# A change to a kernel

A Trainium2 kernel in raw Bass. Each change is traced through the code before it is run; then its result is given, and at the end why.

## The inputs

From the reference program:

~~~python
D_MODEL = 1024
BATCH = 1
SEQ = 256
DEPTH = 2
GRID_W = 64
CTX_LEN = 256
N_EVEN = (DEPTH + 1) // 2
N_ODD = DEPTH // 2
EPS = 1e-6
ROPE_HEAD_DIM = 64
ROPE_FREQS = ROPE_HEAD_DIM // 4
ROPE_BASE = 10000.0
SC_WIDTH = D_MODEL // 2
DA_HEADS = 4
DA_HEAD_DIM = ROPE_HEAD_DIM
DA_V_DIM = 2 * DA_HEAD_DIM
DA_QK_WIDTH = DA_HEADS * 2 * DA_HEAD_DIM
DA_WIDTH = DA_HEADS * DA_V_DIM
Q_BLOCK = 128
EVEN_SPLITS = (SC_WIDTH, 2 * SC_WIDTH, 3 * SC_WIDTH, 3 * SC_WIDTH + DA_QK_WIDTH, 3 * SC_WIDTH + 2 * DA_QK_WIDTH)
EVEN_IN = 3 * SC_WIDTH + 2 * DA_QK_WIDTH + DA_WIDTH
EVEN_OUT = SC_WIDTH + DA_WIDTH
POOL_WINDOWS = (2, 4, 8, 16)
POOL_RADII = tuple(w // 2 for w in POOL_WINDOWS)
POOL_GROUPS = 4
POOL_WIDTH = D_MODEL // 2
POOL_GROUP_DIM = POOL_WIDTH // POOL_GROUPS
RET_HEADS = 4
RET_QK_DIM = ROPE_HEAD_DIM
RET_V_DIM = 2 * RET_QK_DIM
RET_QK_WIDTH = RET_HEADS * RET_QK_DIM
RET_WIDTH = RET_HEADS * RET_V_DIM
RET_CHUNK = 128
ODD_OUT = POOL_WIDTH + RET_WIDTH
TOP_K = 4
def setup_inputs(seed=0):
    out = dict(first_inputs(seed))
    for name, value in second_inputs(seed + 1).items():
        if name != "x":
            out[name + "_2"] = value
    return out
def setup_inputs(seed=0):
    import zlib
    import numpy as np
    out = dict(_drawn_inputs(seed))
    spreads = {}
    factors = {'da_q_norm': 5.52,
     'da_k_norm': 4.811,
     'da_lq1': 7.666,
     'da_lk1': 8.0,
     'da_lq2': 6.449,
     'da_lk2': 8.0,
     'da_subln_g': 2.728,
     'pool_scale': 3.641,
     'ret_gn_g': 6.269,
     'ffn_conv_b': 8.0,
     'g_post_mix_2': 2.937,
     'attn_norm_w_2': 2.945,
     'hgrn_lb_2': 3.703,
     'hgrn_norm_w_2': 6.402,
     'g_post_ffn_2': 4.393,
     'b_router_2': 4.231,
     'b_gu_2': 8.0,
     'b_down_2': 8.0}
    for name, (base, spread) in spreads.items():
        noise = np.random.default_rng([zlib.crc32(name.encode()), seed]).standard_normal(out[name].shape)
        drawn = base * np.exp(spread * noise) if base else spread * noise
        out[name] = __import__('jax').numpy.asarray(drawn.astype(out[name].dtype))
    for name, factor in factors.items():
        out[name] = (out[name] * factor).astype(out[name].dtype)
    return out
~~~

## The kernel

This version passes the check below. Parts that the changes do not touch are left out, as marked.

~~~python
from contextlib import ExitStack
import numpy as np
import concourse.bass as bass
from concourse import mybir
ALU = mybir.AluOpType
ACT = mybir.ActivationFunctionType
AX = mybir.AxisListType
F32 = mybir.dt.float32
I32 = mybir.dt.int32
P = 128
D = 1024
DC = D // P
S = 256
T2 = 512
FFN = 2816
FC = FFN // P
# ... lines 17 to 19 left out
CAP = 64
MAXB = S * 4 // CAP + NE
RING = 12
NARROW = 7
SLOT = 2048
GUC = 8
# ... lines 26 to 37 left out
def offsets(spec):
    at, out = 0, {}
# ... lines 40 to 43 left out
VOFF, NV = offsets(VEC)
TOFF, NT = offsets(TAB)
# ... lines 46 to 81 left out
def program(nc, xin, vec, tab, late, brouter, mod_w, ev_w_in, ev_w_out, od_w_in, od_w_out, pool_w,
            ffn_w_up, ffn_w_down, w_ada, w_in2, w_out2, w_router, w_gu, w_down, out):
    with ExitStack() as ctx:
        def sb(name, shape, dt=F32):
            return ctx.enter_context(nc.sbuf_tensor(name, shape, dt))
        def sem(name):
            return ctx.enter_context(nc.semaphore(name))
        wring = sb("wring", [P, RING, SLOT])
        xT = sb("xT", [P, DC, T2])
        hT = sb("hT", [P, DC, T2])
        big = sb("big", [P, 24, T2])
# ... lines 93 to 95 left out
        modv = sb("modv", [P, 3, 48, 2])
# ... lines 97 to 104 left out
        bank = [ctx.enter_context(nc.psum_tensor(f"bank{i}", [P, 512], F32)) for i in range(8)]
        def V(name, a=0, b=None):
            at, n = VOFF[name]
# ... lines 108 to 110 left out
        def C(name, a=0, b=None):
            at, n = TOFF[name]
            return tabs[:, at + a:at + (n if b is None else b)]
        ident, ones, bd64, rotm = C("ident"), C("ones", 0, P), C("bd64"), C("rot")
        def late_row(i):
            return xT[:, i, S:T2]
# ... lines 117 to 128 left out
        bank_free = [sem(f"bank_free{i}") for i in range(8)]
        w_full = [sem(f"w_full{i}") for i in range(RING)]
        w_used = sem("w_used")
        names = {}
        def G(name):
            if name not in names:
                names[name] = sem(name)
            return names[name]
        turn = {}
        turns = [0] * 8
# ... lines 139 to 152 stand in the diff
            return bank[b]
        def freed(eng, key):
            b, n = turn[key]
            eng.wait_ge(bank_free[b], n + 1)
        def release(ins, key):
            ins.then_inc(bank_free[turn[key][0]], 1)
        block = ctx.enter_context(nc.Block())
        def colsrc(w, c0, n=256, k0=0, k1=8):
            return (w[128 * k0:128 * k1, c0:c0 + n].rearrange("(k p) n -> p k n", p=P), (k1 - k0) * n)
# ... lines 162 to 234 left out
        LP = GL[:, 0:S]
        pgain = sm[:, 112:120]
        NPAIR = FC
        HSUM = [wring[:, NARROW + i // 2, 1024 * (i % 2):1024 * (i % 2) + 1024].rearrange("p (k s) -> p k s", k=4)
                for i in range(4)]
# ... lines 240 to 245 stand in the diff
            for name in ("first", "b22", "t2", "t1", "b21", "t3", "t4"):
                who = i - 1 if name == "b22" else i
                if 0 <= who < NPAIR:
                    order += 1
                    PRODUCTS[who, name] = order
        def pair_banks(i):
            return [bank[4 * (i % 2) + x][:, 0:S] for x in range(4)]
        PAIR_SLOT = {}
        MOE = {}
        MOD_U = (3, 5, 9, 13, 15)
        FILL = {4 + 6 * pr + 2 * i + j: (part, 2 * pr + j) for pr in range(2) for i, part in enumerate((1, 2, 0))
# ... lines 257 to 260 left out
        def _(pe):
            pending = [0]
            def mm(o, l, r, start, stop, inc=None):
                ins = pe.matmul(o, l, r, start=start, stop=stop, skip_group_check=True)
                if inc is not None:
                    ins.then_inc(inc, 1)
                elif pending[0]:
                    ins.then_inc(w_used, 1)
                    pending[0] -= 1
                return ins
            def claim(key, b=None):
                if b is None:
                    b = ringbank[0] % 4
                    ringbank[0] += 1
                turn[key] = (b, turns[b])
                if turns[b]:
                    pe.wait_ge(bank_free[b], turns[b])
                turns[b] += 1
# ... lines 279 to 291 stand in the diff
                    mm(bk[:, 0:s.shape[-1]], mat, s, i == 0, last, fl if last else None)
# ... lines 293 to 299 stand in the diff
            def hwait(n, c):
                if DC * n + c + 1 > seen[0]:
                    seen[0] = DC * n + c + 1
                    pe.wait_ge(G("h_ready"), seen[0])
            def modulation(m, part):
                w = (mod_w[0], mod_w[1], w_ada[0])[m].rearrange("(p t) n -> p t n", t=8)
                bk, fl = claim(("mr", m, part), 7)
                for s in range(4):
                    ws = slot((w[:, 2 * s:2 * s + 2, D * part:D * part + D], 2048)).rearrange("p (k n) -> p k n", k=2)
                    for k in range(2):
                        t = 2 * s + k
                        for g in range(4):
                            mm(bk[32 * g:32 * g + 32, 0:256], cs[:, t, :], ws[:, k, 256 * g:256 * g + 256],
                               t == 0, t == 7, fl if t == 7 and g == 3 else None)
                    done()
            def turn_rows(m, part):
                freed(pe, ("mr", m, part))
                bk, fl = claim(("mod", m, part), 6 if m == 0 else 7)
# ... lines 318 to 320 left out
            def project(keys, src, n, T, wait=True, first=0, tok0=0):
                ws = slot(src).rearrange("p (k n) -> p k n", k=8)
                for cc, key in enumerate(keys):
                    bk, fl = claim(key)
                    for k in range(DC):
                        if wait:
                            hwait(n, k)
                        mm(bk[:, 0:T], ws[:, k, P * cc:P * cc + P], hT[:, k, tok0:tok0 + T],
                           k == 0, k == DC - 1, fl if k == DC - 1 else None)
                done()
            def project_rows(tag, w, c0, n, tiles, cols=range(2)):
                for s in cols:
                    ws = slot(colsrc(w, c0 + 256 * s)).rearrange("p (k n) -> p k n", k=8)
                    for tt in tiles:
                        bk, fl = claim((tag, s, tt))
                        for k in range(DC):
                            hwait(n, k)
                            mm(bk[:, 0:256], hT[:, k, P * tt:P * tt + P], ws[:, k, :],
                               k == 0, k == DC - 1, fl if k == DC - 1 else None)
                    done()
            def contract(tag, w, srcs, T, waits, behind=None):
                ng = (len(srcs) + 7) // 8
                for pair in range(4):
                    b2 = [claim((tag, 2 * pair + cc)) for cc in range(2)]
                    for g in range(ng):
                        k0, k1 = 8 * g, min(8 * g + 8, len(srcs))
                        ws = slot(colsrc(w, 256 * pair, 256, k0, k1)).rearrange("p (k n) -> p k n", n=256)
                        for cc in range(2):
                            for k in range(k0, k1):
                                if pair == 0 and cc == 0:
                                    waits(k)
                                last = k == len(srcs) - 1
                                mm(b2[cc][0][:, 0:T], ws[:, k - k0, P * cc:P * cc + P], srcs[k],
                                   k == 0, last, b2[cc][1] if last else None)
                                if behind and pair == 0 and cc == 0 and k == 3:
                                    behind()
                        done()
            def ffn(l, T):
                n = 1 + 2 * l
                norm(n)
                for jj in range(FC // 2):
                    project([("fa", l, 2 * jj + i) for i in range(2)], colsrc(ffn_w_up[l], 256 * jj), n, T)
                    project([("fb", l, 2 * jj + i) for i in range(2)], colsrc(ffn_w_up[l], FFN + 256 * jj), n, T)
                    if jj == 0:
                        turn_rows(*IN_NORM[n])
                contract(("dn", l), ffn_w_down[l], [big[:, j, 0:T] for j in range(FC)], T,
# ... lines 367 to 375 stand in the diff
                        mm(o, mats[k], movs[k], start and k == 0, k == 3, G("st_prod") if k == 3 else None)
                def weights(ws, kh, nh):
                    return [ws[:, 4 * kh + k, P * nh:P * nh + P] for k in range(4)]
                def sums(i, t):
                    return [WSUM[i % 2][:, t, k, :] for k in range(4)]
                def moving(kh, th):
                    return [hT[:, 4 * kh + k, S * th:S * th + S] for k in range(4)]
                def hsum(x):
                    return [HSUM[x][:, k, :] for k in range(4)]
                def late():
                    last_product(NPAIR - 1)
                def last_product(i):
                    pe.wait_ge(G("st_c22"), i + 1)
                    product(i, "b22", pair_banks(i)[2], weights(own[i], 1, 1), hsum(3))
# ... lines 390 to 395 stand in the diff
                        pe.wait_ge(G("st_out"), i - 1)
                        pe.wait_ge(G("st_c11"), i - 1)
                    if i == 0:
                        for k in range(4):
                            hwait(1, k)
                    product(i, "first", x0, weights(own[i], 0, 0), moving(0, 0), True)
# ... lines 402 to 408 left out
                    product(i, "t2", x1, sums(i, 1), hsum(1), True)
                    product(i, "t1", y0, sums(i, 0), hsum(0), True)
                    pe.wait_ge(G("st_p1"), i + 1)
                    product(i, "b21", x0, weights(own[i], 1, 0), moving(1, 0))
                    pe.wait_ge(G("st_u2"), i + 1)
                    if i == 0:
# ... lines 415 to 428 stand in the diff
            modulation(0, 0)
            turn_rows(0, 0)
            modulation(0, 1)
            turn_rows(0, 1)
            bk, fl = claim("lam")
            pe.wait_ge(G("lam_prod"), 1)
            mm(bk[:, 0:2], ones[0:64, :], sm[0:64, 0:2], True, True, fl)
            win = ev_w_in[0]
            def qk_stat(c):
                freed(pe, ("qk", c))
                stat(("qks", c), bd64, [tmp[:, c % 2, :]], lambda i: None)
            def qk_rot(c):
                pe.wait_ge(G("qk_norm"), c + 1)
                bk, fl = claim(("rot", c), 4 + c % 2)
                mm(bk[:, 0:S], rotm, big[:, c, 0:S], True, True, fl)
            for c2 in range(4):
                project([("qk", 2 * c2), ("qk", 2 * c2 + 1)], colsrc(win, 1536 + 256 * c2), 0, T2)
# ... lines 446 to 457 left out
            def scores(u):
                h, qt = UNITS[u]
                pe.wait_ge(G("qk_rope"), 4 + h + 1)
                k0 = 0 if qt < 2 else S
# ... lines 462 to 481 left out
            def fill(u, held):
                ws = held.rearrange("p (k n) -> p k n", k=8)
                if u < 4:
                    bk, fl = claim(("v0", 1, u))
                    for k in range(DC):
                        mm(bk[:, 0:256], hT[:, k, P * u:P * u + P], ws[:, k, :], k == 0, k == DC - 1,
                           fl if k == DC - 1 else None)
                else:
                    part, j = FILL[u]
                    bk, fl = claim(("g", part, j))
                    for k in range(DC):
                        mm(bk[:, :], ws[:, k, P * (j % 2):P * (j % 2) + P], hT[:, k, :], k == 0, k == DC - 1,
                           fl if k == DC - 1 else None)
            for u in range(len(UNITS) + 2):
                if u < len(UNITS):
                    scores(u)
                    if u == 0:
                        held = slot(colsrc(win, 2560 + 256))
                    elif u >= 4 and u % 2 == 0:
                        part, j = FILL[u]
                        held = slot(colsrc(win, 512 * part + P * j))
                    fill(u, held)
                    if u == 3 or (u >= 4 and u % 2):
                        done()
                if u in MOD_U:
                    modulation(1, MOD_U.index(u))
                if u - 1 in MOD_U:
                    turn_rows(1, MOD_U.index(u - 1))
                if 1 <= u <= len(UNITS):
                    turn_p(u - 1)
                if u >= 2:
# ... lines 513 to 520 stand in the diff
            turn_rows(*IN_NORM[1])
            norm(2)
            win = od_w_in[0]
            project([("rk", 0), ("rk", 1)], colsrc(win, 768), 2, T2)
            turn_rows(*IN_NORM[2])
            project([("rq", 0), ("rq", 1)], colsrc(win, 512), 2, S)
            project_rows("v1", win, 1024, 2, range(4))
            for i in range(4):
                key = ("rk", i) if i < 2 else ("rq", i - 2)
                freed(pe, key)
                bk, fl = claim(("rrot", i))
                mm(bk[:, 0:S], rotm, RK[i][:, 0:S] if i < 2 else RQ[i - 2], True, True, fl)
            def ret_scores(u):
# ... lines 534 to 536 left out
                bk, fl = claim(("ra", u), 4 + u % 2)
                for i in range(2):
                    kt = 2 * pr + i
                    mm(bk[:, S * i:S * i + S], RK[h // 2][q0:q0 + 64, P * kt:P * kt + P],
                       RQ[h // 2][q0:q0 + 64, :], i == 0, i == 1, fl if i == 1 else None)
            def ret_out(h):
                bk, fl = claim(("ro", h))
                for kt in range(4):
                    u = 2 * h + kt // 2
                    freed(pe, ("ra", u))
                    mm(bk[:, 0:S], RV[kt][:, P * h:P * h + P], tmp[:, u % 4, S * (kt % 2):S * (kt % 2) + S],
# ... lines 548 to 566 left out
            ws = slot((pool_w[0].rearrange("g c d -> c g d"), 512))
# ... lines 568 to 605 left out
            def a_pv(pair):
# ... lines 607 to 610 left out
                for i in range(len(hs)):
                    for kt in range(qt + 1):
                        for u, (bk, fl) in zip(pair, bks):
                            h = A2[u][1][i]
                            q0 = 64 * (h % 2)
                            at = P * (i * (qt + 1) + kt)
                            last = i == len(hs) - 1 and kt == qt
# ... lines 618 to 680 left out
            contract("wo2", w_out2[0], CAT2, S, lambda k: pe.wait_ge(G("cat2"), k + 1))
# ... lines 682 to 739 left out
            def wslot(s, e):
                i, uses, last = places[base + s]
                pe.wait_ge(w_full[i], e * 16 + 16 * (uses + 1))
# ... lines 743 to 749 left out
            def kchunk(x, k):
                at = P * (k % 4) + CAP * (k // 4)
                return x[:, at:at + CAP]
            def gather(sels, inc):
                pe.wait_ge(G("m_sel"), sels)
                for tt in range(2):
                    for i in range(2):
                        last = tt == 1 and i == 1
# ... lines 758 to 767 left out
            def gate_up(ts, e, first=None):
                for t in ts:
                    ws = wslot(t, e)
# ... lines 771 to 779 left out
            def down(e):
                for s in range(4):
                    ws = wslot(GUC + s, e).rearrange("p (j n) -> p j n", j=2)
                    for j in range(2):
                        k = 2 * s + j
                        for i in range(2):
                            last = j == 1 and i == 1
# ... lines 787 to 795 left out
            for b in range(4, 8):
                pe.wait_ge(bank_free[b], turns[b])
# ... lines 798 to 848 left out
        def _(act):
            chain = [0]
            def link(ins):
                chain[0] += 1
                ins.then_inc(G("act_chain"), 1)
                act.wait_ge(G("act_chain"), chain[0])
            def A(o, i, f, **kw):
                return act.activation(o, i, f, **kw)
# ... lines 857 to 864 left out
            def norm_root(n, ready):
# ... lines 866 to 868 left out
                for c in range(DC):
                    ready(c)
                    A(hT[:, c, 0:T], xT[:, c, 0:T], ACT.Square).then_inc(G("x_squared"), 1)
                rstd(("stat", n), tmp[:, 0, 0:T], D, T).then_inc(G("rstd"), 1)
# ... lines 873 to 883 left out
            def norm(n, ready):
                norm_root(n, ready)
                norm_affine(n)
# ... lines 887 to 897 left out
            def ffn_seven():
                for i in range(NPAIR + 1):
                    if i < NPAIR:
                        act.wait_ge(G("st_prod"), PRODUCTS[i, "first"])
                        if i >= 2:
                            act.wait_ge(G("st_c22"), i - 1)
                        A(PART[i % 2][0], pair_banks(i)[0], ACT.Copy).then_inc(G("st_p1"), 1)
                    jj = (i - 1) // 2
                    if i % 2:
                        act.wait_ge(G("st_out"), i)
                        act.wait_ge(G("st_c11"), i)
                        for c in range(2):
                            j = 2 * jj + c
                            if j >= 4:
                                act.wait_ge(G("st_act"), j - 3)
                            A(tmp[:, j % 4, :], COUT[0][:, c, :], ACT.Identity, scale=V1("fcw_0", FC + j),
                              bias=V1("fcb_0", j)).then_inc(G("ffn_mid"), 1)
                    if i < NPAIR:
                        act.wait_ge(G("st_prod"), PRODUCTS[i, "b21"])
                        if i >= 2:
                            if i % 2:
                                act.wait_ge(G("st_act"), 2 * jj)
                            else:
                                act.wait_ge(G("st_conv"), i // 2)
                        A(COUT[i % 2][:, 0, 0:S], pair_banks(i)[0], ACT.Copy).then_inc(G("st_c11"), 1)
                    if i % 2:
# ... lines 924 to 929 stand in the diff
                if i >= 2:
                    full(act, ("mod", *MOD_ORDER[i - 2]))
                release(A(rows[:, part % 2, :], bk[:, 0:256], ACT.Copy), ("mr", m, part))
            act.dma_start(vecs[:, :], vec).then_inc(G("vecs_in"), 16)
            act.dma_start(tabs[:, :], tab).then_inc(G("tabs_in"), 16)
# ... lines 935 to 952 left out
            for c in range(8):
# ... lines 954 to 956 left out
                A(big[:, c, :], bk[:, :], ACT.Copy)
# ... lines 958 to 978 left out
            def copy_pt(u):
# ... lines 980 to 984 left out
                release(A(tmp[:, 4 + u % 2, 0:w], bk[:, 0:w], ACT.Copy), ("pt", u))
            def copy_o(u):
                h, qt = UNITS[u]
                bk = full(act, ("o", u))
                release(A(Oh(h)[:, P * qt:P * qt + P], bk[:, 0:P], ACT.Copy), ("o", u))
            def copy_c(j):
                bk = full(act, ("g", 1, j))
                release(A(big[:, 20 + j, :], bk[:, :], ACT.Copy), ("g", 1, j))
# ... lines 993 to 1005 left out
            freed(act, ("o", len(UNITS) - 1))
            full(act, ("g", 0, 3))
            for h in range(4):
                A(hT[:, h, :], Oh(h), ACT.Square).then_inc(G("o_squared"), 1)
            for h in range(4):
# ... lines 1011 to 1017 stand in the diff
            def decay(h):
                if h:
                    act.wait_ge(G("rd_done"), h)
                else:
                    act.wait_ge(G("dist"), 1)
# ... lines 1023 to 1025 left out
            for i in range(2):
                bk = full(act, ("rk", i))
                release(A(RK[i], bk[:, :], ACT.Copy), ("rk", i))
            decay(1)
            for i in range(2):
                bk = full(act, ("rq", i))
                release(A(RQ[i], bk[:, 0:S], ACT.Copy, scale=0.125), ("rq", i))
            decay(2)
            for s in range(2):
                for tt in range(4):
                    bk = full(act, ("v1", s, tt))
                    release(A(RV[tt][:, 256 * s:256 * s + 256], bk[:, 0:256], ACT.Copy), ("v1", s, tt))
# ... lines 1038 to 1042 left out
            for g in range(4):
                bk = full(act, ("rp", g))
                release(A(RCAT[g], bk[:, 0:S], ACT.Copy), ("rp", g))
# ... lines 1046 to 1164 left out
            norm(5, lambda c: act.wait_ge(G("x_mixed"), c + 1))
# ... lines 1166 to 1178 left out
            def take_rows_x(n):
                act.wait_ge(G("m_rows"), n)
                A(XS, bank[7][:, :], ACT.Copy).then_inc(G("m_rows_out"), 1)
# ... lines 1182 to 1184 left out
            def take_act(n):
                act.wait_ge(G("m_at"), n)
                A(AC, bank[6][:, :], ACT.Copy).then_inc(G("m_ac"), 1)
            def take_g(n):
                act.wait_ge(G("m_gt"), n)
                A(SGT, bank[7][:, 0:S], ACT.Copy).then_inc(G("m_sgt"), 1)
# ... lines 1191 to 1204 left out
            for c in range(DC):
                A(hT[:, c, 0:S], bank[c // 2][:, S * (c % 2):S * (c % 2) + S], ACT.Square).then_inc(G("fin_sq"), 1)
# ... lines 1207 to 1210 left out
        def _(dve):
            chain = [0]
            v = dve
            def link(ins):
                chain[0] += 1
                ins.then_inc(G("dve_chain"), 1)
                dve.wait_ge(G("dve_chain"), chain[0])
            def TT(o, a, b, op):
                return v.tensor_tensor(o, a, b, op)
            def TS(o, a, s1, s2, op0, op1=None):
                return v.tensor_scalar(o, a, s1, s2, op0, op1) if op1 is not None else v.tensor_scalar(o, a, s1, None, op0)
            def STT(o, a, s1, b, op0, op1):
                return v.scalar_tensor_tensor(o, a, s1, b, op0, op1)
            MUL, ADD, SUB = ALU.mult, ALU.add, ALU.subtract
            def modulation(m, part):
                w = 2 if m < 2 else 1
                key = ("mod", m, part)
# ... lines 1228 to 1239 left out
            def norm(n):
                T = NORM[n][2]
                dve.wait_ge(G("rstd"), n + 1)
                for c in range(DC):
                    TT(hT[:, c, 0:T], xT[:, c, 0:T], tmp[:, 0, 0:T], MUL).then_inc(G("x_scaled"), 1)
            def residual(tag, m, part, T):
                for c in range(DC):
                    bk = full(dve, (tag, c))
                    for hf in range(T // S):
                        ins = STT(xT[:, c, S * hf:S * hf + S], bk[:, S * hf:S * hf + S],
                                  modv[:, m, 8 * part + c, hf:hf + 1], xT[:, c, S * hf:S * hf + S], MUL, ADD)
                    release(ins, (tag, c))
            def seg(ap, T):
                return ap[:, 0:T].rearrange("p (g s) -> p g s", s=S)
            def ffn(l, T):
                for j in range(FC):
                    t = seg(tmp[:, j % 4, :], T)
                    bk = seg(full(dve, ("fa", l, j)), T)
                    dve.wait_ge(G("ffn_mid"), FC * l + j + 1)
                    link(STT(t[:, :, 1:S], bk[:, :, 0:S - 1], V1(f"fcw_{l}", j), t[:, :, 1:S], MUL, ADD))
                    release(STT(t[:, :, 0:S - 1], bk[:, :, 1:S], V1(f"fcw_{l}", 2 * FC + j), t[:, :, 0:S - 1],
                                MUL, ADD), ("fa", l, j))
                    if j % 2:
                        for i in (j - 1, j):
                            bk = full(dve, ("fb", l, i))
                            dve.wait_ge(G("ffn_silu"), FC * l + i + 1)
                            release(TT(big[:, i, 0:T], tmp[:, i % 4, 0:T], bk[:, 0:T], MUL), ("fb", l, i))
                    if j == 1:
# ... lines 1268 to 1273 stand in the diff
                    b11, b12, b21, b22 = ws[:, 0:4, 0:P], ws[:, 0:4, P:], ws[:, 4:8, 0:P], ws[:, 4:8, P:]
                    t1, t2, t3, t4 = (WSUM[i % 2][:, t] for t in range(4))
                    dve.wait_ge(w_full[at], 16 * (uses + 1))
                    if i >= 2:
                        dve.wait_ge(G("st_prod"), PRODUCTS[i - 2, "t4"])
                    link(TT(t1, b12, b11, SUB))
                    link(TT(t2, b22, t1, SUB))
                    TT(t3, b22, b12, SUB)
                    TT(t4, t2, b21, SUB).then_inc(G("st_wsum"), 1)
                def hidden_sums():
                    for k in range(4):
                        dve.wait_ge(G("h_ready"), DC + 5 + k)
                        link(TT(HSUM[0][:, k, :], hT[:, k, S:T2], hT[:, 4 + k, S:T2], ADD))
                        ins = TT(HSUM[1][:, k, :], HSUM[0][:, k, :], hT[:, k, 0:S], SUB)
                    ins.then_inc(G("st_hsum"), 1)
                    TT(HSUM[2], hT[:, 0:4, 0:S], hT[:, 0:4, S:T2], SUB).then_inc(G("st_hsum"), 1)
                    dve.wait_ge(G("st_hsum"), 1)
                    TT(HSUM[3], hT[:, 4:8, 0:S], HSUM[1], SUB).then_inc(G("st_hsum"), 1)
                def u2(i):
                    p1, q2, q3 = PART[i % 2]
                    dve.wait_ge(G("st_p1"), i + 1)
                    dve.wait_ge(G("st_prod"), PRODUCTS[i, "t2"])
                    TT(q2, pair_banks(i)[1], p1, ADD).then_inc(G("st_u2"), 1)
                def lower(i):
                    x0, x1, y0, y1 = pair_banks(i)
                    p1, q2, q3 = PART[i % 2]
                    dve.wait_ge(G("st_prod"), PRODUCTS[i, "t3"])
                    link(TT(q3, x1, p1, ADD))
                    TT(COUT[i % 2][:, 1, S:T2], y0, q3, ADD).then_inc(G("st_c22"), 1)
                    dve.wait_ge(G("st_prod"), PRODUCTS[i, "t4"])
                    TT(COUT[i % 2][:, 0, S:T2], q3, y1, SUB)
                def upper(i):
                    dve.wait_ge(G("st_prod"), PRODUCTS[i, "b22"])
                    TT(COUT[i % 2][:, 1, 0:S], pair_banks(i)[2], PART[i % 2][1], ADD).then_inc(G("st_out"), 1)
                def convolve(jj):
                    for c in range(2):
                        j = 2 * jj + c
                        t, co = seg(tmp[:, j % 4, :], T2), seg(COUT[0][:, c, :], T2)
                        dve.wait_ge(G("ffn_mid"), j + 1)
                        link(STT(t[:, :, 1:S], co[:, :, 0:S - 1], V1("fcw_0", j), t[:, :, 1:S], MUL, ADD))
                        ins = STT(t[:, :, 0:S - 1], co[:, :, 1:S], V1("fcw_0", 2 * FC + j), t[:, :, 0:S - 1], MUL, ADD)
                    ins.then_inc(G("st_conv"), 1)
                def gate(jj):
                    dve.wait_ge(G("st_out"), 2 * jj + 2)
                    dve.wait_ge(G("st_c11"), 2 * jj + 2)
                    for c in range(2):
                        j = 2 * jj + c
                        dve.wait_ge(G("ffn_silu"), j + 1)
                        TT(big[:, j, :], tmp[:, j % 4, :], COUT[1][:, c, :], MUL).then_inc(G("st_act"), 1)
                dve.wait_ge(w_used, PAIR_SLOT["free"])
                weight_sums(0)
                hidden_sums()
# ... lines 1326 to 1342 stand in the diff
            TT(sm[0:64, 0:1], V("lq1")[0:64], V("lk1")[0:64], MUL)
            TT(sm[0:64, 1:2], V("lq2")[0:64], V("lk2")[0:64], MUL).then_inc(G("lam_prod"), 1)
            TT(sm[:, 32:36], V("hlb", 0, 4), V("hlb", 4, 8), SUB).then_inc(G("lb_diff"), 1)
            dve.wait_ge(G("tabs_in"), 16)
            norm(0)
# ... lines 1348 to 1350 left out
            TS(sm[:, 4:5], sm[:, 2:3], sm[:, 3:4], LAM0, SUB, ADD).then_inc(G("lam"), 1)
            def qk_norm(c):
                dve.wait_ge(G("qk_rstd"), c + 1)
                STT(big[:, c, :], big[:, c, :], V("qg") if c < 4 else V("kg"), tmp[:, 2 + c % 2, :],
                    MUL, MUL).then_inc(G("qk_norm"), 1)
            def turn_pairs(x, t, key):
                bk = full(dve, key)
                release(TT(t, bk[:, 0:S], C("sin"), MUL), key)
# ... lines 1359 to 1377 left out
            def att_p(u):
# ... lines 1379 to 1386 left out
                STT(e0, e0, sm[:, o + 4:o + 5], e1, MUL, SUB).then_inc(G("att_p"), 1)
# ... lines 1388 to 1451 left out
            for g, r in enumerate((1, 2, 4, 8)):
# ... lines 1453 to 1459 left out
                TT(RCAT[g], w_, RCAT[g], SUB).then_inc(G("pooled"), 1)
# ... lines 1461 to 1482 left out
            for h in range(4):
# ... lines 1484 to 1486 left out
                TT(KD[h].rearrange("p (n c) -> p n c", c=HC), b3[:, :, HC - 1:HC].to_broadcast([P, S // HC, HC]), b3,
                   SUB).then_inc(G("scanned"), 1)
# ... lines 1489 to 1558 left out
            TT(pgain, V("gqm"), modv[:, 2, 16:24, 0], MUL).then_inc(G("pgain"), 1)
# ... lines 1560 to 1569 left out
            for c in range(DC):
                link(TT(Y2[c], Y2[c], tmp[:, 0, 0:S], MUL))
                TT(xT[:, c, 0:S], xT[:, c, 0:S], Y2[c], ADD).then_inc(G("x_mixed"), 1)
# ... lines 1573 to 1650 left out
            def take_x(n):
                dve.wait_ge(G("m_x"), n)
                v.tensor_copy(XG, bank[7][:, :]).then_inc(G("m_xg"), 1)
            def activate(n):
                dve.wait_ge(G("m_glu"), n)
                TS(GL, bank[4][:, :], 7.0, None, ALU.min).then_inc(G("m_glu_in"), 1)
                dve.wait_ge(G("m_lin"), n)
                TS(LI, bank[5][:, :], 7.0, -7.0, ALU.min, ALU.max).then_inc(G("m_lin_in"), 1)
                dve.wait_ge(G("m_glu_in"), n)
                dve.wait_ge(G("m_lin_in"), n)
                STT(LI, LI, 1.0, GL, ADD, MUL).then_inc(G("m_prod"), 1)
# ... lines 1662 to 1664 left out
            def take_y(n):
                dve.wait_ge(G("m_y"), n)
                v.tensor_copy(YK, bank[6][:, :]).then_inc(G("m_yk"), 1)
# ... lines 1668 to 1688 left out
            TT(fgain, V("gqf"), modv[:, 2, 40:48, 0], MUL)
# ... lines 1690 to 1692 left out
            gselect(el, nblk - 1, nblk)
            dve.wait_ge(G("fin_rstd"), 1)
            for c in range(DC):
                link(STT(YF[c], bank[c // 2][:, S * (c % 2):S * (c % 2) + S], fgain[:, c:c + 1], tmp[:, 0, 0:S], MUL, MUL))
                TT(xT[:, c, 0:S], xT[:, c, 0:S], YF[c], ADD).then_inc(G("x_final"), 1)
        @block.sync
# ... lines 1699 to 1719 stand in the diff
                return w_down[0, e, 256 * (s - GUC):256 * (s - GUC) + 256, :].rearrange("(j p) n -> p j n", p=P)
            for s in range(RING):
                wait_free(n0 + s)
                load(n0 + s, expert(s, 0), SLOT)
            sp.wait_ge(G("tables"), 1)
            with sp.Fori(1, NE) as e:
                c = sp.value_load(itab[0:1, 1, bass.ds(e - 1, 1)], min_val=0, max_val=MAXB - 2)
                for s in range(RING):
                    sp.wait_ge(G("moe_used"), c * RING + (s + 1))
                    src = (w_gu[0, bass.ds(e, 1), P * s:P * s + P, :].rearrange("a p n -> p (a n)") if s < GUC else
                           w_down[0, bass.ds(e, 1), 256 * (s - GUC):256 * (s - GUC) + 256, :].rearrange(
                               "a (j p) n -> p j (a n)", p=P))
                    load(n0 + s, src, SLOT)
            for c in range(DC):
                sp.wait_ge(G("x_final"), c + 1)
                sp.dma_start(out[P * c:P * c + P, :], xT[:, c, 0:S]).then_inc(G("stored"), 16)
            sp.wait_ge(G("stored"), 16 * DC)
def columns(a):
    return np.asarray(a).reshape(-1, P).T
def kernel(**inputs):
# ... lines 1740 to 1763 left out
    tab, late = tables()
# ... lines 1765 to 1778 left out
~~~

## The check

Each version is built for the chip and then run in the instruction-level simulator with its race detector on. The run must end, and the outputs must be finite and agree with the reference within bounds. A version can fail by a data race, a semaphore race, a deadlock, NaN or inf, wrong values, a read of memory that it has not written, or a refusal by the build. The simulator fills memory that was never written with NaN and refuses most reads of bytes that still belong to an earlier tile. The race detector takes semaphore waits and drains, with what follows from them, as order. Queue order serves between TensorE's matmuls and transposes, except in the row-tile case below; on another engine it does not order a compute instruction's write after an earlier compute instruction's read, whatever the distance. It also counts as data races, when nothing orders them, two engines on one PSUM bank and 32-partition quadrant, reads included; two matmuls from different row tiles of one tiling mode into one bank and quadrant; and two Pool instructions in which different Q7 cores both read or both write the same 16 partitions, the cores being counted from each operand's start partition. A wait on an engine's compute instruction covers its earlier compute instructions. Most reads of SBUF or PSUM bytes last written under another tensor's name are refused, padding included.

## Change 1, to the kernel above

~~~diff
--- before.py
+++ after.py
@@ -139,14 +139,15 @@
         ringbank = [0]
         stream = []
         places = []
-        ring_now = [RING]
+        ring_now = [range(RING)]
         ring_use = [[0, -1] for _ in range(RING)]
-        def place():
-            i = min(range(ring_now[0]), key=lambda i: ring_use[i][1])
+        handed_back = {}
+        def place(pieces=1):
+            i = min(ring_now[0], key=lambda i: ring_use[i][1])
             uses, last = ring_use[i]
-            ring_use[i] = [uses + 1, len(places)]
+            ring_use[i] = [uses + pieces, len(places)]
             places.append((i, uses, last))
-            return i, uses
+            return i, uses + pieces - 1
         def full(eng, key):
             b, n = turn[key]
             eng.wait_ge(bank_full[b], n + 1)
@@ -240,6 +241,13 @@
         WSUM = [wring[:, NARROW + 2 + i, :].rearrange("p (t k n) -> p t k n", t=4, k=4) for i in range(2)]
         PART = [[wring[:, NARROW + 4, 768 * i + S * x:768 * i + S * x + S] for x in range(3)] for i in range(2)]
         COUT = [tmp[:, 4:6, :], big[:, 22:24, :]]
+        DSUM = [wring[:, 4 + i, :].rearrange("p (k s) -> p k s", k=8) for i in range(3)]
+        DPROD = {}
+        for p in range(4):
+            for x, name in enumerate(("first", "t2", "t1", "t3", "t4", "b21", "d11", "b22", "d12", "d21", "d22")):
+                DPROD[p, name] = 11 * p + x + 1
+        def down_banks(p):
+            return [bank[(5 * p + x) % 8][:, 0:S] for x in range(5)]
         PRODUCTS = {}
         order = 0
         for i in range(NPAIR + 1):
@@ -279,13 +287,13 @@
                 return bank[b], bank_full[b]
             def slot(src):
                 stream.append(src)
-                i, uses = place()
+                i, uses = place(len(src) if isinstance(src, list) else 1)
                 pe.wait_ge(w_full[i], 16 * (uses + 1))
                 return wring[:, i, :]
             def done():
                 pending[0] += 1
-            def stat(key, mat, srcs, waits):
-                bk, fl = claim(key)
+            def stat(key, mat, srcs, waits, b=None):
+                bk, fl = claim(key, b)
                 for i, s in enumerate(srcs):
                     waits(i)
                     last = i == len(srcs) - 1
@@ -293,7 +301,7 @@
             def norm(n):
                 T = NORM[n][2]
                 stat(("stat", n), ones, [hT[:, c, 0:T] for c in range(DC)],
-                     lambda c: pe.wait_ge(G("x_squared"), DC * n + c + 1))
+                     lambda c: pe.wait_ge(G("x_squared"), DC * n + c + 1), 4 if n == 2 else None)
                 if n in IN_NORM:
                     modulation(*IN_NORM[n])
             seen = [0]
@@ -367,9 +375,6 @@
                          lambda j: freed(pe, ("fb", l, j)))
             def ffn_seven():
                 norm(1)
-                for b in range(8):
-                    if turns[b]:
-                        pe.wait_ge(bank_free[b], turns[b])
                 own = {}
                 def product(i, name, o, mats, movs, start=False):
                     for k in range(4):
@@ -390,6 +395,10 @@
                     done()
                 for i in range(NPAIR):
                     x0, x1, y0, y1 = pair_banks(i)
+                    if i < 2:
+                        for b in range(4 * i, 4 * i + 4):
+                            if turns[b]:
+                                pe.wait_ge(bank_free[b], turns[b])
                     PAIR_SLOT[i] = len(stream)
                     own[i] = slot(colsrc(ffn_w_up[0], FFN * (i % 2) + 256 * (i // 2))).rearrange("p (k n) -> p k n", k=8)
                     if i >= 2:
@@ -415,14 +424,72 @@
                         pe.wait_ge(G("st_hsum"), 3)
                     product(i, "t3", x1, sums(i, 2), hsum(2))
                     product(i, "t4", y1, sums(i, 3), moving(1, 1), True)
-                ring_now[0] = RING
-                PAIR_SLOT["back"] = len(places) - 1
-                for i in range(NARROW, RING):
-                    ring_use[i][1] = PAIR_SLOT["back"]
-                pe.wait_ge(G("st_out"), NPAIR - 1)
-                pe.wait_ge(G("st_c11"), NPAIR - 1)
-                contract(("dn", 0), ffn_w_down[0], [big[:, j, :] for j in range(FC)], T2,
-                         lambda j: pe.wait_ge(G("st_act"), j + 1), late)
+                ring_now[0] = (0, 1, 2, 3, NARROW, NARROW + 1)
+                for i in (NARROW, NARROW + 1):
+                    handed_back[len(places), i] = True
+                    ring_use[i][1] = len(places) - 1
+                down_seven(late)
+            def down_seven(late):
+                w = ffn_w_down[0]
+                def group(p, g):
+                    return [colsrc(w, 256 * p, 256, k0 + 4 * g, k0 + 4 * g + 4) for k0 in (0, 8)]
+                def act(k0, th):
+                    return [big[:, k0 + k, S * th:S * th + S] for k in range(8)]
+                def run(p, name, o, mats, movs, start=False):
+                    n = len(mats)
+                    for k in range(n):
+                        mm(o, mats[k], movs[k], start and k == 0, k == n - 1, G("dn_prod") if k == n - 1 else None)
+                wsum = [WSUM[k // 4][:, :, k % 4, :] for k in range(8)]
+                for p in range(4):
+                    x0, x1, y0, y1, z = down_banks(p)
+                    DPROD["slots", p] = len(stream)
+                    wg = [slot(group(p, g)).rearrange("p (h k n) -> p h k n", h=2, k=4) for g in range(2)]
+                    wd = slot(colsrc(w, 256 * p, 256, 16, 22)).rearrange("p (k n) -> p k n", n=256)
+                    def raw(h, nh):
+                        return [wg[k // 4][:, h, k % 4, P * nh:P * nh + P] for k in range(8)]
+                    def sums(t):
+                        return [wsum[k][:, t, :] for k in range(8)]
+                    def direct(nh):
+                        return [wd[:, k, P * nh:P * nh + P] for k in range(6)]
+                    def kept(x):
+                        return [DSUM[x][:, k, :] for k in range(8)]
+                    if p == 0:
+                        pe.wait_ge(G("st_out"), NPAIR - 1)
+                        pe.wait_ge(G("st_c11"), NPAIR - 1)
+                        pe.wait_ge(G("st_act"), 16)
+                    if p >= 2:
+                        pe.wait_ge(G("dn_res"), 2 * (p - 1))
+                    run(p, "first", x0, raw(0, 0), act(0, 0), True)
+                    if p == 0:
+                        late()
+                        pe.wait_ge(G("dn_hsum"), 4)
+                    pe.wait_ge(G("dn_wsum"), 2 * p + 2)
+                    run(p, "t2", x1, sums(1), kept(1), True)
+                    run(p, "t1", y0, sums(0), kept(0), True)
+                    pe.wait_ge(G("dn_u2"), p + 1)
+                    run(p, "t3", x1, sums(2), act(0, 1))
+                    if p == 0:
+                        pe.wait_ge(G("st_out"), NPAIR)
+                        pe.wait_ge(G("st_c11"), NPAIR)
+                    else:
+                        pe.wait_ge(G("dn_c11"), p)
+                    run(p, "t4", y1, sums(3), act(8, 1), True)
+                    run(p, "b21", x0, raw(1, 0), act(8, 0))
+                    if p == 0:
+                        pe.wait_ge(G("st_act"), FC)
+                    run(p, "d11", x0, direct(0), [big[:, 16 + k, 0:S] for k in range(6)])
+                    pe.wait_ge(G("dn_c22"), p + 1)
+                    run(p, "b22", y0, raw(1, 1), kept(2))
+                    run(p, "d12", y0, direct(1), [big[:, 16 + k, 0:S] for k in range(6)])
+                    run(p, "d21", y1, direct(0), [big[:, 16 + k, S:T2] for k in range(6)])
+                    run(p, "d22", z, direct(1), [big[:, 16 + k, S:T2] for k in range(6)], True)
+                    for i in range(3):
+                        done()
+                ring_now[0] = range(RING)
+                for i in (4, 5, 6, NARROW + 2, NARROW + 3, NARROW + 4):
+                    handed_back[len(places), i] = False
+                    ring_use[i][1] = len(places) - 1
+                pe.wait_ge(G("dn_res"), 6)
             pe.wait_ge(G("tabs_in"), 16)
             norm(0)
             pe.wait_ge(G("cond"), 1)
@@ -513,8 +580,8 @@
                     pv(u - 2)
             for h in range(4):
                 stat(("os", h), ones, [hT[:, h, :]], lambda i: pe.wait_ge(G("o_squared"), h + 1))
-            ring_now[0] = NARROW
-            PAIR_SLOT["free"] = max(ring_use[i][1] for i in range(NARROW, RING)) + 1
+            ring_now[0] = range(4)
+            PAIR_SLOT["free"] = max(ring_use[i][1] for i in range(4, RING)) + 1
             contract("wo0", ev_w_out[0], [Yc(j) for j in range(4)] + [Oh(h) for h in range(4)], T2,
                      lambda k: freed(pe, ("g", 0, k)) if k < 4 else pe.wait_ge(G("o_normed"), k - 3))
             ffn_seven()
@@ -924,6 +991,14 @@
                         act.wait_ge(G("st_conv"), jj + 1)
                         for j in (2 * jj, 2 * jj + 1):
                             A(tmp[:, j % 4, :], tmp[:, j % 4, :], ACT.Silu).then_inc(G("ffn_silu"), 1)
+            def down_seven():
+                for p in range(4):
+                    act.wait_ge(G("dn_prod"), DPROD[p, "first"])
+                    if p == 1:
+                        act.wait_ge(G("st_out"), NPAIR)
+                    if p >= 2:
+                        act.wait_ge(G("dn_c22"), p - 1)
+                    A(PART[p % 2][0], down_banks(p)[0], ACT.Copy).then_inc(G("dn_p1"), 1)
             def take_rows(m, part):
                 bk = full(act, ("mr", m, part))
                 i = MOD_ORDER.index((m, part))
@@ -1011,7 +1086,8 @@
                 rstd(("os", h), tmp[:, h, :], P, T2).then_inc(G("o_rstd"), 1)
             norm(1, lambda c: freed(act, ("wo0", c)))
             ffn_seven()
-            norm(2, lambda c: freed(act, (("dn", 0), c)))
+            down_seven()
+            norm(2, lambda c: act.wait_ge(G("dn_res"), c + 1))
             act.dma_start(xT[:, 2:DC, S:T2], late.rearrange("p (k s) -> p k s", s=S)).then_inc(G("late_loaded"), 16)
             link(A(sm[:, 24:32], vecs[:, VOFF["decf"][0]:VOFF["decf"][0] + 8], ACT.Exp))
             link(A(sm[:, 24:32], sm[:, 24:32], ACT.Copy, scale=-1.0))
@@ -1268,6 +1344,58 @@
                         modulation(*IN_NORM[1 + 2 * l])
                 residual(("dn", l), l, 5, T)
             def ffn_seven():
+                def down_weight_sums(p, g):
+                    at, uses, last = places[DPROD["slots", p] + g]
+                    ws = wring[:, at, :].rearrange("p (h k n) -> p h k n", h=2, k=4)
+                    b11, b12, b21, b22 = ws[:, 0, :, 0:P], ws[:, 0, :, P:], ws[:, 1, :, 0:P], ws[:, 1, :, P:]
+                    t1, t2, t3, t4 = (WSUM[g][:, t] for t in range(4))
+                    dve.wait_ge(w_full[at], 16 * (uses + 2))
+                    if p:
+                        dve.wait_ge(G("dn_prod"), DPROD[p - 1, "t4"])
+                    else:
+                        dve.wait_ge(G("st_prod"), PRODUCTS[NPAIR - 2 + g, "t4"])
+                    link(TT(t1, b12, b11, SUB))
+                    link(TT(t2, b22, t1, SUB))
+                    TT(t3, b22, b12, SUB)
+                    TT(t4, b21, t2, SUB).then_inc(G("dn_wsum"), 1)
+                def down_hidden_sums(jj):
+                    k = 2 * jj - 8
+                    a11, a21 = big[:, k:k + 2, 0:S], big[:, k:k + 2, S:T2]
+                    a12, a22 = big[:, k + 8:k + 10, 0:S], big[:, k + 8:k + 10, S:T2]
+                    s1, s2, s4 = (DSUM[x][:, k:k + 2, :] for x in range(3))
+                    dve.wait_ge(G("st_act"), 2 * jj + 2)
+                    link(TT(s1, a21, a22, ADD))
+                    link(TT(s2, s1, a11, SUB))
+                    TT(a21, a11, a21, SUB)
+                    TT(s4, a12, s2, SUB).then_inc(G("dn_hsum"), 1)
+                def add_to_x(c, hf, src):
+                    return STT(xT[:, c, S * hf:S * hf + S], src, modv[:, 0, 40 + c, hf:hf + 1],
+                               xT[:, c, S * hf:S * hf + S], MUL, ADD)
+                def down_results(p):
+                    x0, x1, y0, y1, z = down_banks(p)
+                    p1, q2, q3 = PART[p % 2]
+                    co = COUT[p % 2]
+                    c21, c12, c22 = co[:, 0, S:T2], co[:, 1, 0:S], co[:, 1, S:T2]
+                    dve.wait_ge(G("dn_p1"), p + 1)
+                    dve.wait_ge(G("dn_prod"), DPROD[p, "t2"])
+                    TT(q2, x1, p1, ADD).then_inc(G("dn_u2"), 1)
+                    dve.wait_ge(G("dn_prod"), DPROD[p, "t3"])
+                    link(TT(q3, x1, p1, ADD))
+                    TT(c22, y0, q3, ADD).then_inc(G("dn_c22"), 1)
+                    if p < 3:
+                        down_weight_sums(p + 1, 0)
+                        down_weight_sums(p + 1, 1)
+                    dve.wait_ge(G("dn_prod"), DPROD[p, "d11"])
+                    add_to_x(2 * p, 0, x0).then_inc(G("dn_c11"), 1)
+                    dve.wait_ge(G("dn_prod"), DPROD[p, "d12"])
+                    link(TT(c12, y0, q2, ADD))
+                    add_to_x(2 * p + 1, 0, c12)
+                    dve.wait_ge(G("dn_prod"), DPROD[p, "d21"])
+                    link(TT(c21, y1, q3, ADD))
+                    add_to_x(2 * p, 1, c21).then_inc(G("dn_res"), 1)
+                    dve.wait_ge(G("dn_prod"), DPROD[p, "d22"])
+                    link(TT(c22, z, c22, ADD))
+                    add_to_x(2 * p + 1, 1, c22).then_inc(G("dn_res"), 1)
                 def weight_sums(i):
                     at, uses, last = places[PAIR_SLOT[i]]
                     ws = wring[:, at, :].rearrange("p (k n) -> p k n", k=8)
@@ -1326,17 +1454,23 @@
                 for i in range(NPAIR):
                     if i + 1 < NPAIR:
                         weight_sums(i + 1)
+                    else:
+                        down_weight_sums(0, 0)
                     if i:
                         upper(i - 1)
                         if i % 2 == 0:
                             gate(i // 2 - 1)
+                            if 4 <= i // 2 - 1 < 8:
+                                down_hidden_sums(i // 2 - 1)
                     u2(i)
                     if i % 2:
                         convolve(i // 2)
                     lower(i)
+                down_weight_sums(0, 1)
                 upper(NPAIR - 1)
                 gate(NPAIR // 2 - 1)
-                residual(("dn", 0), 0, 5, T2)
+                for p in range(4):
+                    down_results(p)
                 modulation(*IN_NORM[1])
             v.memset(cs[:, :, :], 0.0).then_inc(G("cs_zero"), 1)
             dve.wait_ge(G("vecs_in"), 16)
@@ -1699,21 +1833,28 @@
         def _(sp):
             sp.dma_start(xT[:, :, :], xin).then_inc(G("x_loaded"), 16)
             n0 = MOE["slot0"]
-            def load(n, src, w):
+            def load(n, src, w, at=0):
                 i = places[n][0]
-                sp.dma_start(wring[:, i, 0:w] if len(src.shape) == 2 else
-                             wring[:, i, 0:w].rearrange("p (k n) -> p k n", k=src.shape[1]),
+                sp.dma_start(wring[:, i, at:at + w] if len(src.shape) == 2 else
+                             wring[:, i, at:at + w].rearrange("p (k n) -> p k n", k=src.shape[1]),
                              src).then_inc(w_full[i], 16)
             def wait_free(n):
                 i, uses, last = places[n]
                 if last >= 0:
-                    sp.wait_ge(w_used, min(last + 1, n))
-                if last == PAIR_SLOT["back"]:
-                    sp.wait_ge(G("st_prod"), PRODUCTS[NPAIR - 1, "b22"])
-                    sp.wait_ge(G("st_out"), NPAIR)
-            for n, (src, w) in enumerate(stream):
+                    sp.wait_ge(w_used, last + 1)
+                if (last + 1, i) in handed_back:
+                    if handed_back[last + 1, i]:
+                        sp.wait_ge(G("st_prod"), PRODUCTS[NPAIR - 1, "b22"])
+                    else:
+                        sp.wait_ge(G("dn_prod"), DPROD[3, "d22"])
+                        sp.wait_ge(G("dn_res"), DC)
+            for n, src in enumerate(stream):
                 wait_free(n)
-                load(n, src, w)
+                if isinstance(src, list):
+                    for x, (piece, w) in enumerate(src):
+                        load(n, piece, w, w * x)
+                else:
+                    load(n, *src)
             def expert(s, e):
                 if s < GUC:
                     return w_gu[0, e, P * s:P * s + P, :]
~~~

### Trace

1. Hunks in order.
- `place(pieces)`, `ring_now` as an iterable, `handed_back`: ring slots and `w_full` counts.
- `DSUM` (slots 4-6), `DPROD`, `down_banks(p)` = banks (5p+x)%8.
- `slot` accepts lists; `stat` takes a bank; norm 2's statistic goes to bank 4.
- PE `ffn_seven`: the all-bank wait is split into banks 0-3 at i=0 and 4-7 at i=1.
- PE `down_seven`: new products, `dn_prod`; at the end `dn_res` >= 6.
- Before `wo0` the ring becomes `range(4)`.
- ACT: `down_seven` copies x0 to PART; norm 2 waits on `dn_res`.
- DVE: `down_weight_sums`, `down_hidden_sums`, `down_results`.
- SP: two-piece loads, `last + 1`, `handed_back` waits.

2. Is the algebra right? S1=A21+A22, S2=S1-A11, S3=A11-A21 (in place over a21), S4=A12-S2. T1=B12-B11, T2=B22-T1, T3=B22-B12, and t4=B21-T2. q2=P1+S2T2, q3=q2+S3T3, c22=q3+S1T1, c12=q2+S1T1+S4B22, c21=q3+A22(B21-T2), x0=A11B11+A12B21. That is Winograd's form with the sign of t4 folded in. The direct chunks 16-21 are added to x0, y0, y1, and through z to c22. The algebra closes.

3. Two-piece loads. `group(p,g)` gives widths 1024 at offsets 0 and 1024, seen as (h=2, k=4, n=256). The old `uses` is stored, so DVE waits 16*(uses+2); `place` returns uses+1, so PE waits 16*(uses+2). Both DMAs must land. Consistent.

4. Ring at the handover. Call the entry of pair i N+i. The loop ends with slots 0-3 holding pairs 18-21 in some order. Slots 7 and 8 get last=N+21. For p=0 the three smallest are N+18, N+19, N+20, needing `w_used` >= N+19, N+20, N+21. Pair 20's `done()` is carried by pair 21's `t2` matmul, so no load of p=0 waits on `late()`. p=1 takes pair 21's slot, then 7 and 8, whose loads wait for `PRODUCTS[21,"b22"]`, the last reader of HSUM. p=2 reuses p=0's slots; its count is carried by p=1's `first`. No cycle.

5. Slots 4, 5, 6, 9, 10, 11 return with `dn_prod` d22 of p=3 and `dn_res` >= 8, which cover DSUM, WSUM and PART readers. The three pending counts ride on norm 2's statistic or earlier matmuls. Closed. The MoE entries are twelve successive `place()` calls, so they take twelve distinct slots.

6. Is DSUM written into live weights? DVE first waits `w_used >= PAIR_SLOT["free"]`, now the maximum over slots 4-11, and from `wo0` on the ring is `range(4)`. Closed.

7. Hidden sums: jj=4..7 gives k=0,2,4,6. Each waits `st_act >= 2*jj+2`; a21 is overwritten only after two links. PE reads `act(0,1)` after `dn_hsum >= 4` and `act(0,0)` is not overwritten. Chunks 16-21 are read after `st_act >= 22`. Closed.

8. Weight sums: g=0 waits `PRODUCTS[20,"t4"]` (WSUM[0]), g=1 waits `PRODUCTS[21,"t4"]` (WSUM[1]). For later p, `DPROD[p-1,"t4"]`. PE waits `dn_wsum >= 2p+2`, all 8 for p=3. Closed.

9. PART and COUT. ACT's PART[0][0] at p=0 follows `first`, which followed `st_out >= 21`, after `lower(20)`. p=1 waits `st_out >= 22`; p=2 and 3 wait `dn_c22` 1 and 2, after the q3 read. COUT[0] is last read by `convolve(10)` before `gate(10)` waits `ffn_silu`; COUT[1] by `gate(10)`, before p=0's links. c22's second use follows the c12 link. Closed.

10. Banks: p=0 has 0,1,2,3,4; p=1 has 5,6,7,0,1; p=2 has 2,3,4,5,6; p=3 has 7,0,1,2,3.
- p=0: banks 0-3 were pair 20's, cleared by `st_out` and `st_c11` >= 21; bank 4 by 22.
- p=1: 5-7 cleared by `st_out >= 22`; y1=bank 0 by `dn_c11 >= 1`; z=bank 1 by `dn_c22 >= 1`.
- p=2: 2, 3, 4 by `dn_res >= 2`; bank 5 by `dn_c11 >= 2`; bank 6 by `dn_c22 >= 2`.
- p=3: 7, 0, 1 by `dn_res >= 4`; bank 2 by `dn_c11 >= 3`; bank 3 by `dn_c22 >= 3`.
Inside a p, `t3` and `b21` follow `dn_u2` (after ACT's copy), and `b22` follows `dn_c22`. Closed. Each bank has one group, so `start` clears no neighbour.

11. The split bank wait: pair 0 writes only banks 0-3, and banks 4-7 are waited before pair 1's first product. Norm 1's modulation rows in bank 7 are covered there. Closed.

12. What follows `down_seven`? PE ends with `pe.wait_ge(G("dn_res"), 6)`, which means p=0..2 are finished. Banks 7, 0, 1, 2, 3 of p=3 may still have DVE readers. These banks are not in `turns`, so `claim` does not protect them. The next instructions are `turn_rows(*IN_NORM[1])`, then `norm(2)`. Norm 2's statistic uses bank 4 and waits `x_squared`, which ACT raises after `dn_res >= c+1`, so everything after its last matmul is covered, including its modulation in bank 7.

13. `turn_rows` comes earlier. It does `freed(pe, ("mr", m, part))` and `claim(("mod", m, part), 6 if m == 0 else 7)`. Which bank? `IN_NORM` is in a left-out line. In DVE's `ffn_seven`, `modulation(*IN_NORM[1])` comes after all results, which already use `modv[:, 0, 40 + c]`, m=0's last part; norm 1 and `wo0` need m=0's earlier parts before that. m=1's parts 0..4 are done through `MOD_U`, leaving (1,5). So m is not 0 and the bank is 7.

14. Is bank 7 free? It is p=3's x0. DVE reads it in `add_to_x(2 * p, 0, x0).then_inc(G("dn_c11"), 1)`, the fourth `dn_c11`. PE waits `dn_c11` only up to 3. Its last waits are `dn_c22 >= 4`, raised before that read, and `dn_res >= 6`, raised at the end of p=2, also before it. The two `bank_free[7]` waits concern the rows that ACT took out before pair 1. None carries p=3's read of x0. PE issues b22, d12, d21, d22 (26 matmuls) and then writes bank 7; that is distance in time, not order.

15. Lines 318 to 320, the rest of the body of `turn_rows`, are left out; a wait there would need to cover DVE's read of x0, as `dn_c11` 4 or `dn_res` 7 does, and the diff does not touch them while both semaphores are new. The page "PSUM — Partial Sum Buffer" of the Trainium skill asks for a semaphore guard by bank and quadrant between two engines. DVE reads all 128 partitions of bank 7, so the quadrants overlap whichever ones PE writes.

16. Norm 2 on ACT: `dn_res` reaches 2p+1 after both halves of chunk 2p and 2p+2 after both of 2p+1. Closed.

17. Weighing: algebra, ring, counts and scratch all close. The one open place is the transpose into bank 7 right after `dn_res >= 6`, unordered with DVE's read of p=3's x0. It does not depend on schedule for a detector that goes by waits. Values would probably survive, and no cycle was found. The forecast is a data race on PSUM bank 7, with the residual doubt in the unseen `IN_NORM`.

Verdict before the run: it fails with a data race (chance of passing: 16 in 100).

### Result

The version failed with a data race.

~~~text
PsumBankConflict: PSUM bank conflict (core 0): PE WRITE(bank7) and the earlier DVE READ(bank7) both use PSUM bank 7, partitions 0-31, and nothing orders them: the earlier instruction is DVE instruction #575 and engine PE is only synchronized with DVE instructions through #574.
Prior Instruction I-7224 : DVE TensorScalarPtr wait:S[dn_prod]>=40 out=[dt.float32@xT_set+3072:[[4096, 128], [1, 256]]] in=[dt.float32@bank7_set:[[512, 128], [1, 256]], dt.float32@modv_set+92:[[288, 128], [1, 1]], dt.float32@xT_set+3072:[[4096, 128], [1, 256]]] op0=AluOpType.mult reverse0=False op1=AluOpType.add reverse1=False apply_transpose=False is_tensor_scalar_addr=False is_scalar_tensor_tensor=True is_tensor_tensor_scan=False negate_second_output=False  update:S[dn_c11]++1
Current Instruction I-2370 :  PE Matmult wait:S[bank_free7]>=17 out=[dt.float32@bank7_set:[[512, 128], [1, 128]]] in=[dt.float32@tabs_set:[[2194, 128], [1, 128]], dt.float32@rows_set+256:[[512, 128], [1, 128]]] start_tensor_calc=True stop_tensor_calc=True is_transpose=True tile_size=(128, 128) tile_position=(0, 0) 
~~~

## Trying a fix

Steps 12 to 14 found it. DVE #575 waits dn_prod>=40, which is DPROD[3, "d11"], and updates dn_c11: `add_to_x(2 * p, 0, x0)` at p=3. The matmul waiting on bank_free7 is the transpose of `turn_rows`. A repair can make PE wait for the fourth dn_c11, DVE's last read of bank 7.

~~~diff
--- before.py
+++ after.py
@@ -490,5 +490,5 @@
                     handed_back[len(places), i] = False
                     ring_use[i][1] = len(places) - 1
-                pe.wait_ge(G("dn_res"), 6)
+                pe.wait_ge(G("dn_c11"), 4)
             pe.wait_ge(G("tabs_in"), 16)
             norm(0)
~~~

The fourth dn_c11 is raised by the very read that collides, and DVE issues it after the sixth dn_res, so bank 4 stays covered for norm 2. It needs only d11 of p=3, which PE has already issued, so no cycle arises. Banks 0 to 3 are rewritten only after h_ready, behind all eight dn_res. The remaining risk is a later fault that this stop hid, in the handed-back slots or unseen lines. Chance of passing: 87 in 100.

The patched version passed the check.

The pass confirms the missing order; it is a simulator run, and the patched version was not run on a chip. The patch cures the fault and keeps the change; it gives up the overlap of the transpose with the read of x0. The same wait could stand just before `turn_rows(*IN_NORM[1])`. The forecast's "It needs only d11 of p=3" is false: DVE also waits for ACT's fourth `dn_p1`, which PE's `dn_u2` wait already covers. Its sentence on banks 0 to 3 rests on left-out lines, since no printed line raises `h_ready`.

## Why change 1 failed

The rule comes from the simulator's message and the Trainium skill's page "PSUM — Partial Sum Buffer": two engines on one bank and 32-partition quadrant need a semaphore between them. Before the change, `contract` waited for `st_act` up to 22, which DVE raised after its last pair read of bank 7, and its own results lay in claimed banks.

On a chip the same order is missing. If the accesses overlap, the page gives `PSUM_COLLISION`, status 1004.

The trace in hindsight. Steps 12 to 14 reached the real cause, and step 14 decided it.

Step 12 is false in "Banks 7, 0, 1, 2, 3 of p=3 may still have DVE readers": bank 0 is x1, last read before the fourth `dn_c22`, which PE awaited. Four banks remain: 7, 1, 2, 3.

Step 13 inferred the bank with `IN_NORM` unseen, and step 15 rested on the unseen body of `turn_rows`; the message settles both. Step 5's twelve `place()` calls rest on left-out lines. Step 17's "Values would probably survive" is a guess that no run shows. The patched version's pass settles the closed doubts about ring, counts and scratch for the simulator only.

To carry over. When products write PSUM banks outside the claim bookkeeping, list each engine's last read of each such bank at the block's exit, and check that the next write to the bank is ordered after those reads: for example by a wait on a semaphore raised by the read or by a later compute instruction of its engine, directly or through the waits of other engines.
